# A change to a kernel

A Trainium2 kernel in Tile for eight cores. Each change is traced through the code before it is run; then its result is given, and at the end why.

## The inputs

From the reference program:

~~~python
D_MODEL = 1024
BATCH = 1
SEQ = 256
DEPTH = 4
N_MIXERS = 3
N_A = (DEPTH + 2) // 3
N_B = (DEPTH + 1) // 3
N_C = DEPTH // 3
D_RNN = 1280
A_HEADS = 16
A_HEAD_DIM = D_RNN // A_HEADS
A_CONV = 4
LRU_C = 8.0
D_SGU = D_MODEL
SGU_CHUNK = 128
SGU_GROUPS = 8
SGU_GROUP_DIM = D_SGU // SGU_GROUPS
D_CONV = D_MODEL
C_CONV = 3
D_FF = 4 * D_MODEL
EPS = 1e-6
kernel_name = "hybrid_rglru_sgu_shortconv_trunk"
_drawn_inputs = setup_float32
def setup_float32(seed: int = 0) -> dict:
    key = jax.random.key(0)
    ks = jax.random.split(key, 24)
    f32 = jnp.float32
    def w(k, shape, fan_in):
        return jax.random.normal(k, shape, f32) * (fan_in ** -0.5)
    def gain(k, shape):
        return 1.0 + 0.1 * jax.random.normal(k, shape, f32)
    def bias(k, shape, scale=0.1):
        return scale * jax.random.normal(k, shape, f32)
    a_c = jax.random.uniform(ks[11], (N_A, D_RNN), f32, minval=0.9, maxval=0.999)
    a0 = a_c ** (1.0 / LRU_C)
    a_lambda = jnp.log(a0) - jnp.log1p(-a0)
    return {
        "x": jax.random.normal(ks[0], (BATCH, SEQ, D_MODEL), f32),
        "norm_mix_g": gain(ks[1], (DEPTH, D_MODEL)),
        "norm_mlp_g": gain(ks[2], (DEPTH, D_MODEL)),
        "final_norm_g": gain(ks[3], (D_MODEL,)),
        "a_w_in": w(ks[4], (N_A, D_MODEL, 2 * D_RNN), D_MODEL),
        "a_conv_w": w(ks[5], (N_A, A_CONV, D_RNN), A_CONV),
        "a_conv_b": bias(ks[6], (N_A, D_RNN)),
        "a_gate_a_w": w(ks[7], (N_A, A_HEADS, A_HEAD_DIM, A_HEAD_DIM), A_HEAD_DIM),
        "a_gate_a_b": bias(ks[8], (N_A, D_RNN)),
        "a_gate_x_w": w(ks[9], (N_A, A_HEADS, A_HEAD_DIM, A_HEAD_DIM), A_HEAD_DIM),
        "a_gate_x_b": bias(ks[10], (N_A, D_RNN)),
        "a_lambda": a_lambda,
        "a_w_out": w(ks[12], (N_A, D_RNN, D_MODEL), D_RNN),
        "b_w_in": w(ks[13], (N_B, D_MODEL, 2 * D_SGU), D_MODEL),
        "b_norm_g": gain(ks[14], (N_B, D_SGU)),
        "b_w_s": w(ks[15], (N_B, SGU_GROUPS, SGU_CHUNK, SGU_CHUNK), SGU_CHUNK),
        "b_s_bias": gain(ks[16], (N_B, SGU_GROUPS, SGU_CHUNK)),
        "b_w_out": w(ks[17], (N_B, D_SGU, D_MODEL), D_SGU),
        "c_w_in": w(ks[18], (N_C, D_MODEL, 3 * D_CONV), D_MODEL),
        "c_conv_w": w(ks[19], (N_C, C_CONV, D_CONV), C_CONV),
        "c_w_out": w(ks[20], (N_C, D_CONV, D_MODEL), D_CONV),
        "mlp_w1": w(ks[21], (DEPTH, D_MODEL, D_FF), D_MODEL),
        "mlp_w2": w(ks[22], (DEPTH, D_FF, D_MODEL), D_FF),
    }
def setup_float32(seed=0):
    import zlib
    import numpy as np
    out = dict(_drawn_inputs(seed))
    spreads = {}
    factors = {'a_gate_a_b': 4.762}
    for name, (base, spread) in spreads.items():
        noise = np.random.default_rng([zlib.crc32(name.encode()), seed]).standard_normal(out[name].shape)
        drawn = base * np.exp(spread * noise) if base else spread * noise
        out[name] = __import__('jax').numpy.asarray(drawn.astype(out[name].dtype))
    for name, factor in factors.items():
        out[name] = (out[name] * factor).astype(out[name].dtype)
    return out
def setup_inputs():
    return {k: jnp.asarray(v).astype(jnp.bfloat16) for k, v in setup_float32(0).items()}
~~~

## The kernel

This version passes the check below.

~~~python
import concourse.bass as bass
import concourse.tile as tile
from concourse import mybir
BF = mybir.dt.bfloat16
F32 = mybir.dt.float32
ALU = mybir.AluOpType
AF = mybir.ActivationFunctionType
GROUPS = [list(range(8))]
EPS = 1e-6
TINY = 1e-37
LN2 = 0.6931471805599453
D = 1024
C0 = 0.7978845608028654
C1 = 0.044715 * C0
AFTER_RECV = [(3, 4), (4, 2), (4, 4), (2, 1), (2, 4), (2, 2), (0, 0), (0, 0)]
AFTER_GATH = [(2, 8), (0, 0), (4, 4), (1, 2), (2, 3), (0, 0), (0, 0), (0, 0)]
MESH = ("core_a", "core_b", "hbm")
def input_shard_spec():
    return {
        "a_conv_w": (None, None, MESH),
        "a_conv_b": (None, MESH),
        "a_gate_a_w": (None, MESH, None, None),
        "a_gate_a_b": (None, MESH),
        "a_gate_x_w": (None, MESH, None, None),
        "a_gate_x_b": (None, MESH),
        "a_lambda": (None, MESH),
        "a_w_out": (None, MESH, None),
        "b_norm_g": (None, MESH),
        "b_w_s": (None, MESH, None, None),
        "b_s_bias": (None, MESH, None),
        "b_w_out": (None, MESH, None),
        "c_conv_w": (None, None, MESH),
        "c_w_out": (None, MESH, None),
        "mlp_w1": (None, None, MESH),
        "mlp_w2": (None, MESH, None),
    }
class Trunk:
    def __init__(self, tc, ins, outs):
        self.tc, self.nc, self.ins, self.out = tc, tc.nc, ins, outs[0]
    def build(self, const, wts, work, xps, zps, ops):
        self.const, self.wts, self.work = const, wts, work
        self.xps, self.zps, self.ops = xps, zps, ops
        self.recv = [[const.tile([128, D], BF, name=f"recv{s}{h}") for h in range(2)] for s in range(4)] * 2
        self.gath = [[const.tile([128, 8, 128], BF, name=f"gath{s}{h}") for h in range(2)] for s in range(4)] * 2
        self.rbc = {s: [const.tile([128, 8, 16], F32, name=f"rbc{s}{h}") for h in range(2)] for s in (2, 4, 6)}
        self.vst = [const.tile([128, 8], F32, name=f"vst{h}") for h in range(2)]
        shared = [t[:] for row in self.recv[:4] + self.gath[:4] + list(self.rbc.values()) for t in row]
        shared += [t[:] for t in self.vst]
        n_sems = 16 + 17 + 6 + 2
        ET = mybir.EngineType
        order = [ET.PE, ET.DVE, ET.Activation, ET.Pool, ET.SP]
        with self.tc.collective(replica_groups=GROUPS, shared_outs=shared, sems=n_sems) as cc:
            self.cc, self.sem_i = cc, 0
            with self.tc.manual_schedule(engines=set(order)):
                self.start()
                self.run()
    def run(self):
        def adv(g, n=1):
            for _ in range(n):
                next(g, None)
        def mix(*turns):
            for g, n in zip(turns[::2], turns[1::2]):
                adv(g, n)
        def unit(g, prev, late=False):
            mix(g, 2, prev, 2, g, 1)
            if late:
                adv(g, 99)
            mix(prev, 1, g, 99)
        a0, a1 = [self.mixer_a(0, 0, h) for h in range(2)]
        adv(a0)
        self.first_rb(0)
        self.first_rb(1)
        self.params_a()
        adv(a0)
        self.params_lam()
        mix(a0, 3, a1, 1, a0, 1, a1, 1, a0, 2, a1, 1, a0, 2, a1, 1, a0, 1, a1, 2)
        self.warm(2)
        mix(a1, 1, a0, 99)
        self.late_gains()
        mix(a1, 1)
        o = self.own(0, 0, "M")
        self.warm(7)
        mix(o, 2, a1, 1)
        self.warm(4)
        mix(a1, 99, o, 1)
        o, m = self.own(0, 1, "M"), self.mlp(1, 0, 0)
        mix(m, 1, o, 2, m, 2, o, 1)
        adv(m, 99)
        self.late_constants()
        self.late_diags()
        unit(self.mlp(1, 0, 1), self.own(1, 0, "B"))
        b0, b1 = [self.mixer_b(2, h) for h in range(2)]
        o = self.own(1, 1, "B")
        adv(b0)
        self.warm(4)
        mix(b0, 1, o, 1, b0, 1, o, 1)
        self.warm(3)
        mix(b0, 1, o, 1)
        self.warm(2)
        adv(b0)
        self.load_more(5)
        mix(b1, 1, b0, 2)
        self.warm(3)
        mix(b1, 1, b0, 1, b1, 1, b0, 2, b1, 1, b0, 99, b1, 1)
        self.warm(4)
        mix(b1, 3)
        o = self.own(2, 0, "M")
        mix(o, 2, b1, 2)
        self.warm(1)
        mix(b1, 99, o, 1)
        unit(self.mlp(3, 1, 0), self.own(2, 1, "M"), True)
        unit(self.mlp(3, 1, 1), self.own(3, 0, "C"))
        unit(self.mixer_c(4, 0), self.own(3, 1, "C"))
        self.warm(1)
        unit(self.mixer_c(4, 1), self.own(4, 0, "M"), True)
        unit(self.mlp(5, 2, 0), self.own(4, 1, "M"), True)
        unit(self.mlp(5, 2, 1), self.own(5, 0, "A"))
        a0, a1 = [self.mixer_a(6, 1, h) for h in range(2)]
        o = self.own(5, 1, "A")
        mix(a0, 4, o, 2)
        self.warm(1)
        mix(a0, 2, o, 1, a0, 1)
        self.load_more(8)
        self.warm(3)
        mix(a1, 1)
        self.warm(1)
        mix(a1, 1, a0, 1, a1, 1, a0, 1, a1, 1, a0, 2, a1, 2, a0, 99)
        self.warm(5)
        mix(a1, 2)
        o = self.own(6, 0, "M")
        mix(o, 2, a1, 1)
        self.warm(7)
        mix(a1, 99, o, 1)
        unit(self.mlp(7, 3, 0), self.own(6, 1, "M"), True)
        o = self.finish(0)
        unit(self.mlp(7, 3, 1), o)
        adv(o, 99)
        adv(self.finish(1), 99)
    def send(self, dst, src, **pat):
        cc = self.cc
        sem = cc.sems[self.sem_i]
        self.sem_i += 1
        inc = cc.remote_dma_broadcast_einops(dst, src, remote_sem=sem, **pat)
        cc.wait_inc(sem, inc, acquire=[dst])
    def slices(self, name, l, n, width, parts, step):
        t = self.wts.tile([128, 8, len(parts), width], BF, name=name + str(l))
        out = []
        for part in parts:
            src = self.ins[n][l][:, bass.ds(self.pid * width + part * step, width)].rearrange("(k p) c -> p k c", p=128)
            for k in range(0, 8, 4):
                out.append((t[:, k:k + 4, parts.index(part), :], src[:, k:k + 4, :]))
        return t, out
    def rows(self, name, src, n, p, cut=1):
        t = self.wts.tile([p, n, src.shape[-1]], BF, name=name)
        v = src.rearrange("(k p) c -> p k c", p=p)
        return t, [(t[:, k:k + cut, :], v[:, k:k + cut, :]) for k in range(0, n, cut)]
    def weights(self):
        ins = self.ins
        self.pid = self.nc.sync.partition_id()
        self.w_a_in, self.w_a_out, self.w1, self.w2 = [], [], [], []
        loads = {}
        for l in range(2):
            t, p = self.slices("wain", l, "a_w_in", 160, (1, 0), 1280)
            self.w_a_in.append(t)
            t, q = self.rows(f"waout{l}", ins["a_w_out"][l], 2, 80)
            self.w_a_out.append(t)
            loads["A%d" % l] = p + q
        for l in range(4):
            t, p = self.rows(f"w1{l}", ins["mlp_w1"][l], 8, 128, 1 if l else 2)
            self.w1.append(t)
            t, q = self.rows(f"w2{l}", ins["mlp_w2"][l], 4, 128)
            self.w2.append(t)
            if l:
                q = [(d[:, :, n * 512:n * 512 + 512], v[:, :, n * 512:n * 512 + 512]) for d, v in q for n in range(2)]
            loads["M%d" % l] = p + q
        self.w_b_in, p = self.slices("wbin", 0, "b_w_in", 128, (0, 1), 1024)
        self.w_b_out, q = self.rows("wbout", ins["b_w_out"][0], 1, 128)
        loads["B"] = p + q
        self.w_c_in, p = self.slices("wcin", 0, "c_w_in", 128, (1, 2, 0), 1024)
        self.w_c_out, q = self.rows("wcout", ins["c_w_out"][0], 1, 128)
        loads["C"] = p + q
        return loads
    def load(self, pieces):
        for dst, src in pieces:
            self.nc.sync.dma_start(out=dst, in_=src)
    def load_more(self, n):
        part, self.later = self.later[:n], self.later[n:]
        if part:
            d = part[0][0]
            self.nc.gpsimd.memset(d[0:1, 0:1] if len(d.shape) == 2 else d[0:1, 0:1, 0:1], 0.0)
            self.load(part)
    def start(self):
        nc, ins, C, work = self.nc, self.ins, self.const, self.work
        x = ins["x"][0]
        loads = self.weights()
        self.later = loads["B"] + loads["M1"] + loads["C"] + loads["M2"] + loads["A1"] + loads["M3"]
        nc.scalar.preload_act_table_set("natural_log_exp_and_others")
        x_in = []
        p1 = C.tile([32, 128], BF, name="par1")
        p2 = [C.tile([16, 80], BF, name="par2"), C.tile([4, 80], BF, name="par2b")]
        self.par8 = C.tile([80, 20], F32, name="par8T")
        self.dg = C.tile([81, 2, 8, 80], BF, name="dga")
        p3 = C.tile([44, 128], BF, name="par3")
        self.gw = C.tile([81, 2, 2, 2, 80], BF, name="gatew")
        for h in range(2):
            t = C.tile([128, D], BF, name=f"xin{h}")
            nc.scalar.dma_start(out=t[:], in_=x[h * 128:(h + 1) * 128, :])
            x_in.append(t)
            if h == 0:
                nc.scalar.dma_start(out=p1[:], in_=ins["norm_mix_g"].rearrange("l (b p) -> (l b) p", p=128))
        self.load(loads["A0"][0:2])
        x_own = C.tile([16, 2, D], BF, name="xown")
        self.load(loads["A0"][2:])
        for h in range(2):
            nc.sync.dma_start(out=x_own[:, h, :], in_=x[bass.ds(self.pid * 16 + h * 128, 16), :])
        for o, n, src in ((0, 32, ins["norm_mlp_g"].rearrange("l (b p) -> (l b) p", p=128)), (32, 8, ins["final_norm_g"].rearrange("(b p) -> b p", p=128)),
                          (40, 1, ins["b_norm_g"][:, :]), (41, 3, ins["c_conv_w"][0])):
            nc.sync.dma_start(out=p3[o:o + n, :], in_=src)
        self.load(loads["M0"])
        ws_in = C.tile([128, 128], BF, name="wsin")
        sb_row = C.tile([1, 128], BF, name="sbrow")
        self.late_in = (p3, ws_in, sb_row)
        nc.sync.dma_start(out=ws_in[:], in_=ins["b_w_s"][0, 0])
        nc.sync.dma_start(out=sb_row[:], in_=ins["b_s_bias"][0])
        nc.vector.memset(self.dg[:, 1], 0.0)
        self.load_gates(nc.sync, 1)
        idf = C.tile([128, 128], F32, name="identf")
        nc.gpsimd.memset(idf[:], 1.0)
        nc.gpsimd.affine_select(out=idf[:], in_=idf[:], pattern=[[-1, 128]], compare_op=ALU.is_equal, fill=0.0, base=0, channel_multiplier=1)
        nc.gpsimd.dma_start(out=p2[0][:], in_=ins["a_conv_w"].rearrange("l t (h p) -> (l t h) p", p=80))
        nc.gpsimd.dma_start(out=p2[1][:], in_=ins["a_lambda"].rearrange("l (h p) -> (l h) p", p=80))
        nc.gpsimd.memset(self.dg[:, 0], 0.0)
        self.load_gates(nc.gpsimd, 0)
        V = nc.vector
        zeros = C.tile([128, 128], BF, name="zerosb")
        V.memset(zeros[:], 0.0)
        self.zeros = C.tile([128, 512], BF, name="zeros5")
        V.memset(self.zeros[:], 0.0)
        self.spare = self.xps.tile([128, 512], F32, name="spare")
        self.warm(5)
        self.onesm = C.tile([128, 128], BF, name="onesm")
        V.memset(self.onesm[:], 1.0 / D)
        self.onesb = C.tile([1, 128], BF, name="onesb")
        V.memset(self.onesb[:], 1.0)
        idb = C.tile([128, 128], BF, name="identb")
        V.tensor_copy(idb[:], idf[:])
        self.idf, self.idb = idf, idb
        self.sel = C.tile([128, 16], F32, name="self32")
        V.tensor_reduce(out=self.sel[:], in_=idf[:].rearrange("p (r t) -> p t r", r=8), axis=mybir.AxisListType.X, op=ALU.add)
        self.selb = C.tile([128, 16], BF, name="selb")
        V.tensor_copy(self.selb[:], self.sel[:])
        self.sel_cur = [self.selb, self.selb]
        self.xr = [C.tile([81, 2, 260], BF, name=f"xr{l}") for l in range(2)]
        self.hs = [C.tile([80, 2, 256], F32, name=f"hs{l}") for l in range(2)]
        self.pc = C.tile([128, 258], BF, name="pc")
        self.xc = [C.tile([81, 2, 128], BF, name=f"xc{h}") for h in range(2)]
        V.memset(self.xr[0][:], 1.0)
        V.memset(self.xr[0][0:80, :, 0:3], 0.0)
        for t in self.xc:
            V.memset(t[:], 1.0)
        self.p2 = p2
        ps = self.zps.tile([128, 128], F32, name="z")
        nc.tensor.matmul(ps[:, 0:32], p1[:], idb[0:32, 0:32], start=True, stop=True)
        self.warm(1)
        self.g_mix = C.tile([128, 32], F32, name="gmix")
        V.tensor_copy(self.g_mix[:], ps[:, 0:32])
        self.h_cur, self.rb_cur, rstd = [], [], []
        for h in range(2):
            ms = C.tile([128, 1], F32, name=f"ms{h}")
            nc.scalar.activation(self.w1[3][:, 0:2, :], x_in[h][:].rearrange("p (a b) -> p a b", a=2), AF.Square, scale=1.0 / 32.0, accum_out=ms[:])
            self.rsqrt(ms[:], ms[:])
            rstd.append(ms)
        for h in range(2):
            hT = work.tile([128, D], BF, name="snd")[:].rearrange("p (b t) -> p b t", b=8)
            for n in range(2):
                ps = self.ops.tile([128, 4, 128], F32, name="o")
                for j in range(4):
                    b = n * 4 + j
                    nc.tensor.matmul(ps[:, j, :], x_in[h][:, b * 128:(b + 1) * 128], idb[:], start=True, stop=True)
                V.tensor_tensor(out=hT[:, n * 4:n * 4 + 4, :], in0=ps[:], in1=self.g_mix[:, n * 4:n * 4 + 4].unsqueeze(2).to_broadcast([128, 4, 128]), op=ALU.mult)
            self.h_cur.append(hT)
            self.warm(2 - h)
        self.rstd0 = rstd
        self.params_taps()
        xp = self.xps.tile([128, 2, 8, 16], F32, name="xp")
        self.xp = [xp[:, h] for h in range(2)]
        nc.tensor.matmul(xp[:], zeros[:], self.zeros[:, 0:256], start=True, stop=True)
        self.xp_init = x_own
    def params_taps(self):
        nc, idb = self.nc, self.idb
        ps = self.zps.tile([128, 128], F32, name="z")
        nc.tensor.matmul(ps[0:80, 0:16], self.p2[0][:], idb[0:16, 0:16], start=True, stop=True)
        nc.scalar.activation(self.par8[:, 0:16], ps[0:80, 0:16], AF.Copy)
        self.diag_a(nc.gpsimd, 0)
    def params_a(self):
        nc, idb = self.nc, self.idb
        ps = self.zps.tile([128, 128], F32, name="z")
        nc.tensor.matmul(ps[0:80, 0:4], self.p2[1][:], idb[0:4, 0:4], start=True, stop=True)
        nc.scalar.activation(self.par8[:, 16:20], ps[0:80, 0:4], AF.Copy)
    def params_lam(self):
        nc, C, V = self.nc, self.const, self.nc.vector
        lam = self.par8[:, 16:20]
        t = C.tile([80, 4], F32, name="lamt")
        t2 = C.tile([80, 4], F32, name="lamt2")
        nc.scalar.activation(t[:], lam, AF.Abs)
        nc.scalar.activation(t[:], t[:], AF.Exp, scale=-1.0)
        nc.scalar.activation(t[:], t[:], AF.Ln, bias=1.0)
        V.tensor_scalar(out=t2[:], in0=lam, scalar1=-1.0, scalar2=0.0, op0=ALU.mult, op1=ALU.max)
        V.tensor_tensor(out=t[:], in0=t[:], in1=t2[:], op=ALU.add)
        V.tensor_scalar(out=t[:], in0=t[:], scalar1=16.0, scalar2=1e-37, op0=ALU.mult, op1=ALU.max)
        self.lnc = C.tile([80, 4], F32, name="lnc")
        nc.scalar.activation(self.lnc[:], t[:], AF.Ln)
    def first_rb(self, h):
        ps = self.zps.tile([128, 128], F32, name="z")
        self.nc.tensor.matmul(ps[:], self.rstd0[h][:].to_broadcast([128, 128]), self.idf[:], start=True, stop=True)
        rb = self.work.tile([128, 8, 16], F32, name="rb0")
        self.nc.vector.tensor_copy(rb[:].rearrange("p r t -> p (r t)"), ps[:])
        self.rb_cur.append(rb)
    def load_gates(self, q, l):
        for g, nm in enumerate(("a", "x")):
            q.dma_start(out=self.gw[0:80, l, g, :, :], in_=self.ins[f"a_gate_{nm}_w"][l].rearrange("h i j -> i h j"))
            q.dma_start(out=self.gw[80:81, l, g, :, :], in_=self.ins[f"a_gate_{nm}_b"][l:l + 1].rearrange("o (h j) -> o h j", h=2))
        q.dma_start(out=self.dg[80:81, l, 6:8, :], in_=self.ins["a_conv_b"][l:l + 1].rearrange("o (h j) -> o h j", h=2))
    def init_xp(self, h):
        nc = self.nc
        x_own = self.xp_init
        for b in range(8):
            nc.tensor.matmul(self.xp[h][:, b, :], x_own[:, h, b * 128:(b + 1) * 128], self.idb[0:16, 0:16], start=False, stop=True, skip_group_check=True)
    def warm(self, n):
        for _ in range(n):
            self.nc.tensor.matmul(self.spare[:], self.zeros[:, 0:128], self.zeros[:], start=True, stop=True)
    def diag_a(self, eng, l):
        eng.tensor_tensor(
            out=self.dg[0:80, l], in0=self.idb[0:80, 0:80].unsqueeze(1).to_broadcast([80, 8, 80]),
            in1=self.par8[:, l * 8:l * 8 + 8].unsqueeze(2).to_broadcast([80, 8, 80]), op=ALU.mult)
    def late_gains(self):
        ps = self.zps.tile([128, 128], F32, name="z")
        self.nc.tensor.matmul(ps[:, 0:44], self.late_in[0][:], self.idb[0:44, 0:44], start=True, stop=True)
        self.par = self.const.tile([128, 44], F32, name="parT")
        self.nc.vector.tensor_copy(self.par[:], ps[:, 0:44])
    def late_diags(self):
        nc, C, idb = self.nc, self.const, self.idb
        self.dc = C.tile([128, 3, 128], BF, name="dgc")
        nc.gpsimd.tensor_tensor(
            out=self.dc[:], in0=idb[:].unsqueeze(1).to_broadcast([128, 3, 128]),
            in1=self.par[:, 41:44].unsqueeze(2).to_broadcast([128, 3, 128]), op=ALU.mult)
        self.diag_a(nc.gpsimd, 1)
    def late_constants(self):
        nc, C, V, idb = self.nc, self.const, self.nc.vector, self.idb
        nc.gpsimd.memset(self.xr[1][:], 1.0)
        nc.gpsimd.memset(self.xr[1][0:80, :, 0:3], 0.0)
        nc.gpsimd.memset(self.pc[:, 0:2], 0.0)
        _, ws_in, sb_row = self.late_in
        ps = self.zps.tile([128, 128], F32, name="z")
        nc.tensor.matmul(ps[:], ws_in[:], idb[:], start=True, stop=True)
        self.wsT = C.tile([128, 128], BF, name="wsT")
        V.tensor_copy(self.wsT[:], ps[:])
        nc.gpsimd.affine_select(out=self.wsT[:], in_=self.wsT[:], pattern=[[1, 128]], compare_op=ALU.is_ge, fill=0.0, base=0, channel_multiplier=-1)
        ps = self.zps.tile([128, 128], F32, name="z")
        nc.tensor.matmul(ps[:], self.onesb[:], sb_row[:], start=True, stop=True)
        self.sbias = C.tile([128, 128], F32, name="sbias")
        V.tensor_copy(self.sbias[:], ps[:])
    def rsqrt(self, out, in_, p=128):
        nc = self.nc
        nc.scalar.activation(out, in_, AF.Ln, bias=EPS)
        nc.scalar.activation(out, out, AF.Exp, scale=-0.5)
    def hblk(self, h, b):
        t = self.h_cur[h]
        return t[:, b, :]
    def rb(self, h, p=128, n=1):
        v = self.rb_cur[h][0:p].rearrange("p r t -> p (r t)")
        return v if n == 1 else v.unsqueeze(1).to_broadcast([p, n, 128])
    def project(self, s, h, lhs, rhs):
        nc = self.nc
        snd = self.work.tile([128, D], BF, name="snd")
        ps = [self.ops.tile([128, 512], F32, name="o") for _ in range(2)]
        last = len(lhs) - 1
        first = range(max(1, len(lhs) // 2))
        rest = range(len(first), len(lhs))
        for ks in (first, rest):
            for n in range(2):
                if n and len(lhs) == 1 and ks is first:
                    yield
                for k in ks:
                    nc.tensor.matmul(ps[n][:], lhs[k], rhs(k, slice(n * 512, (n + 1) * 512)), start=k == 0, stop=k == last)
            if ks is first and len(lhs) == 4:
                yield
        nc.vector.tensor_copy(snd[:, 0:512], ps[0][:])
        nc.scalar.activation(snd[:, 512:1024], ps[1][:], AF.Copy)
        self.send(self.recv[s][h][:], snd[:], rearrange="R (S t) f -> S (R t) f")
        self.load_more(AFTER_RECV[s][h])
    def own(self, s, h, nxt):
        nc, work = self.nc, self.work
        xp, r = self.xp[h], self.recv[s][h]
        for b in range(8):
            nc.tensor.matmul(xp[:, b, :], r[:, b * 128:(b + 1) * 128], self.sel_cur[h][:], start=False, stop=True, skip_group_check=True)
        yield
        layer = (s + 1) // 2
        g = self.par[:, 8 * layer:8 * layer + 8] if nxt == "M" else self.g_mix[:, 8 * layer:8 * layer + 8]
        xg = work.tile([128, 8, 16], BF, name="xg")
        nc.vector.tensor_tensor(out=xg[:], in0=xp[:], in1=g.unsqueeze(2).to_broadcast([128, 8, 16]), op=ALU.mult)
        self.send(self.gath[s][h][:], xg[:].rearrange("p b t -> p (b t)"), repeat="R p f -> S p R f")
        self.load_more(AFTER_GATH[s][h])
        self.h_cur[h] = self.gath[s][h][:].rearrange("p r (b t) -> p b r t", b=8)
        sq = work.tile([128, 8, 16], BF, name="sq")
        nc.scalar.activation(sq[:], xp[:], AF.Square)
        yield
        st = self.stats(sq)
        if nxt == "M":
            ri = work.tile([128, 16], F32, name="ri")
            nc.vector.tensor_scalar(out=ri[:], in0=st, scalar1=EPS, scalar2=None, op0=ALU.add)
            nc.vector.reciprocal(out=ri[:], in_=ri[:])
            self.scale_sel(h, ri)
        else:
            rs = work.tile([128, 16], F32, name="rs")
            self.rsqrt(rs[:], st)
            self.send(self.rbc[s + 1][h][:], rs[:], repeat="R p f -> S p R f")
            self.rb_cur[h] = self.rbc[s + 1][h]
            if nxt == "C":
                self.scale_sel(h, rs)
            else:
                self.sel_cur[h] = self.selb
    def stats(self, sq):
        st = self.zps.tile([128, 16], F32, name="z")
        for b in range(8):
            self.nc.tensor.matmul(st[:], self.onesm[:], sq[:, b, :], start=b == 0, stop=b == 7)
        return st[:]
    def scale_sel(self, h, f):
        t = self.work.tile([128, 16], BF, name="selx")
        self.nc.vector.tensor_tensor(out=t[:], in0=self.sel[:], in1=f[:], op=ALU.mult)
        self.sel_cur[h] = t
    def gelu_poly(self, t, x):
        self.nc.vector.scalar_tensor_tensor(out=t, in0=t, scalar=C0 / C1, in1=x, op0=ALU.add, op1=ALU.mult)
    def mlp(self, s, l, h):
        nc = self.nc
        hid = self.work.tile([128, 4, 128], BF, name="hid")
        for f in range(0, 4, 2):
            ps = self.zps.tile([128, 2, 128], F32, name="z")
            for j in range(2):
                for k in range(8):
                    nc.tensor.matmul(ps[:, j, :], self.w1[l][:, k, (f + j) * 128:(f + j + 1) * 128], self.hblk(h, k), start=k == 0, stop=k == 7)
            r = self.work.tile([128, 2, 128], F32, name="relu")
            nc.scalar.activation(r[:], ps[:], AF.Relu)
            if f:
                yield
            nc.vector.tensor_tensor(out=hid[:, f:f + 2, :], in0=ps[:], in1=r[:], op=ALU.mult)
            if not f:
                yield
        yield from self.project(s, h, [hid[:, k, :] for k in range(4)], lambda k, c: self.w2[l][:, k, c])
    def mixer_a(self, s, l, h):
        nc, work = self.nc, self.work
        w = self.w_a_in[l]
        V, S = nc.vector, nc.scalar
        xr, hs, o = self.xr[l], self.hs[l], h * 128
        def tile(name):
            return work.tile([80, 2, 128], F32, name=name)
        def bank():
            return self.zps.tile([80, 2, 128], F32, name="z")
        def proj(z, part, hd):
            for k in range(8):
                nc.tensor.matmul(z, w[:, k, part, hd * 80:(hd + 1) * 80], self.hblk(h, k), start=k == 0, stop=k == 7)
        zx, cv = [bank(), bank()], []
        for hd in range(2):
            proj(zx[hd][:, 0, :], 0, hd)
        yield
        for hd in range(2):
            V.tensor_tensor(out=xr[0:80, hd, 3 + o:131 + o], in0=zx[hd][:, 0, :], in1=self.rb(h, 80), op=ALU.mult)
            cv.append(bank())
            for tap in range(4):
                nc.tensor.matmul(cv[hd][:, 0, :], self.dg[:, l, tap * 2 + hd, :], xr[:, hd, o + tap:o + tap + 128], start=tap == 0, stop=tap == 3)
            if hd == 0:
                zg = bank()
            proj(zg[:, hd, :], 1, hd)
        yield
        xc = self.xc[h]
        for hd in range(2):
            V.tensor_copy(xc[0:80, hd, :], cv[hd][:, 0, :])
        yield
        q = self.zps.tile([80, 2, 2, 128], F32, name="z")
        for g in range(2):
            for hd in range(2):
                nc.tensor.matmul(q[:, g, hd, :], self.gw[:, l, g, hd, :], xc[:, hd, :], start=True, stop=True)
        e = work.tile([80, 3, 2, 128], F32, name="a_e")
        sg = work.tile([80, 2, 2, 128], F32, name="a_sg")
        ww, a, m, lo = tile("a_w"), tile("a_a"), tile("a_m"), tile("a_lo")
        for g in range(2):
            S.activation(e[:, g], q[:, g], AF.Exp, scale=-1.0)
        yield
        gx, gt = tile("a_gx"), tile("a_gt")
        V.tensor_tensor(out=gx[:], in0=zg[:], in1=self.rb(h, 80, 2), op=ALU.mult)
        nc.gpsimd.tensor_tensor(out=gt[:], in0=gx[:], in1=gx[:], op=ALU.mult)
        yield
        S.activation(e[:, 0], e[:, 0], AF.Ln, bias=1.0)
        yield
        for hd in range(2):
            S.activation(ww[:, hd, :], e[:, 0, hd, :], AF.Exp, scale=-1.0, bias=self.lnc[:, l * 2 + hd:l * 2 + hd + 1])
        S.activation(e[:, 1], e[:, 1], AF.Ln, bias=1.0)
        self.gelu_poly(gt[:], gx[:])
        V.scalar_tensor_tensor(out=lo[:], in0=ww[:], scalar=2.0, in1=ww[:], op0=ALU.subtract, op1=ALU.mult)
        yield
        S.activation(m[:], ww[:], AF.Exp, scale=-1.0, bias=LN2)
        S.activation(sg[:, 0], e[:, 1], AF.Exp, scale=-1.0)
        nc.gpsimd.tensor_tensor(out=sg[:, 0], in0=sg[:, 0], in1=xc[0:80], op=ALU.mult)
        S.activation(e[:, 2], gt[:], AF.Exp, scale=-2.0 * C1)
        V.scalar_tensor_tensor(out=m[:], in0=m[:], scalar=2.0, in1=lo[:], op0=ALU.subtract, op1=ALU.min)
        yield
        S.activation(m[:], m[:], AF.Ln, scale=-0.5, bias=TINY)
        S.activation(e[:, 2], e[:, 2], AF.Ln, bias=1.0)
        S.activation(m[:], m[:], AF.Exp, scale=0.5)
        V.tensor_tensor(out=lo[:], in0=sg[:, 0], in1=m[:], op=ALU.mult)
        S.activation(sg[:, 1], e[:, 2], AF.Exp, scale=-1.0)
        nc.gpsimd.tensor_tensor(out=gt[:], in0=sg[:, 1], in1=gx[:], op=ALU.mult)
        S.activation(a[:], ww[:], AF.Exp, scale=-0.5)
        yield
        if s == 0:
            self.init_xp(h)
        y = work.tile([80, 2, 128], BF, name="a_y")
        for hd in range(2):
            init = 0.0 if h == 0 else hs[:, hd, o - 1:o]
            V.tensor_tensor_scan(out=hs[:, hd, o:o + 128], data0=a[:, hd, :], data1=lo[:, hd, :], initial=init, op0=ALU.mult, op1=ALU.add)
        yield
        for hd in range(2):
            V.tensor_tensor(out=y[:, hd, :], in0=hs[:, hd, o:o + 128], in1=gt[:, hd, :], op=ALU.mult)
        yield
        yield from self.project(s, h, [y[:, k, :] for k in range(2)], lambda k, c: self.w_a_out[l][:, k, c])
    def mixer_b(self, s, h):
        nc, work = self.nc, self.work
        w = self.w_b_in
        z = [self.zps.tile([128, 128], F32, name="z") for _ in range(2)]
        for part in (1, 0):
            for k in range(8):
                nc.tensor.matmul(z[part][:], w[:, k, part, :], self.hblk(h, k), start=k == 0, stop=k == 7)
        yield
        x = work.tile([128, 2, 128], F32, name="b_x")
        t = work.tile([128, 2, 128], F32, name="b_t")
        v = work.tile([128, 128], BF, name="b_v")
        u = work.tile([128, 128], F32, name="b_u")
        def gelu(part, out):
            nc.vector.tensor_tensor(out=x[:, part], in0=z[part][:], in1=self.rb(h), op=ALU.mult)
            nc.scalar.activation(t[:, part], x[:, part], AF.Square)
            yield
            self.gelu_poly(t[:, part], x[:, part])
            nc.scalar.activation(t[:, part], t[:, part], AF.Exp, scale=-2.0 * C1)
            nc.scalar.activation(t[:, part], t[:, part], AF.Ln, bias=1.0)
            yield
            nc.scalar.activation(t[:, part], t[:, part], AF.Exp, scale=-1.0)
            nc.vector.tensor_tensor(out=out[:], in0=t[:, part], in1=x[:, part], op=ALU.mult)
        yield from gelu(1, v)
        yield
        sq = work.tile([128, 128], BF, name="b_sq")
        nc.scalar.activation(sq[:], v[:], AF.Square)
        ss = self.zps.tile([128, 1], F32, name="z")
        nc.tensor.matmul(ss[:], sq[:], self.onesm[:, 0:1], start=True, stop=True)
        sv = work.tile([128, 1], F32, name="b_sv")
        nc.vector.tensor_copy(sv[:], ss[:])
        self.send(self.vst[h][:], sv[:], repeat="R p f -> S p (R f)")
        vt = self.zps.tile([128, 128], F32, name="z")
        nc.tensor.matmul(vt[:], v[:], self.idb[:], start=True, stop=True)
        yield
        rest = gelu(0, u)
        next(rest)
        yield
        next(rest)
        yield
        rv = work.tile([128, 1], F32, name="b_rv")
        nc.vector.tensor_reduce(out=rv[:], in_=self.vst[h][:], axis=mybir.AxisListType.X, op=ALU.add)
        self.rsqrt(rv[:], rv[:])
        vs = work.tile([128, 128], BF, name="b_vs")
        nc.vector.tensor_scalar(out=vs[:], in0=vt[:], scalar1=rv[:], scalar2=None, op0=ALU.mult)
        mx = self.zps.tile([128, 128], F32, name="z")
        nc.tensor.matmul(mx[:], vs[:], self.wsT[:], start=True, stop=True)
        yield
        next(rest, None)
        yield
        m = work.tile([128, 128], F32, name="b_m")
        nc.vector.scalar_tensor_tensor(out=m[:], in0=mx[:], scalar=self.par[:, 40:41], in1=self.sbias[:], op0=ALU.mult, op1=ALU.add)
        y = work.tile([128, 128], BF, name="b_y")
        nc.vector.tensor_tensor(out=y[:], in0=m[:], in1=u[:], op=ALU.mult)
        yield
        yield from self.project(s, h, [y[:]], lambda k, c: self.w_b_out[:, 0, c])
    def mixer_c(self, s, h):
        nc, work = self.nc, self.work
        w, o = self.w_c_in, h * 128
        z = []
        for part in range(3):
            ps = self.zps.tile([128, 128], F32, name="z")
            for k in range(8):
                nc.tensor.matmul(ps[:], w[:, k, part, :], self.hblk(h, k), start=k == 0, stop=k == 7)
            z.append(ps)
        gc, xv, gb = z
        self.warm(1)
        yield
        t = work.tile([128, 128], F32, name="c_t")
        nc.vector.tensor_tensor(out=t[:], in0=self.rb(h), in1=self.rb(h), op=ALU.mult)
        nc.vector.tensor_tensor(out=t[:], in0=gc[:], in1=t[:], op=ALU.mult)
        nc.vector.tensor_tensor(out=self.pc[:, 2 + o:130 + o], in0=xv[:], in1=t[:], op=ALU.mult)
        gbs = work.tile([128, 128], F32, name="c_gb")
        nc.scalar.activation(gbs[:], gb[:], AF.Copy)
        cv = self.zps.tile([128, 128], F32, name="z")
        for tap in range(3):
            nc.tensor.matmul(cv[:], self.dc[:, tap, :], self.pc[:, o + tap:o + tap + 128], start=tap == 0, stop=tap == 2)
        y = work.tile([128, 128], BF, name="c_y")
        nc.vector.tensor_tensor(out=y[:], in0=cv[:], in1=gbs[:], op=ALU.mult)
        yield
        yield from self.project(s, h, [y[:]], lambda k, c: self.w_c_out[:, 0, c])
    def finish(self, h):
        nc, work = self.nc, self.work
        xp, r = self.xp[h], self.recv[7][h]
        for b in range(8):
            nc.tensor.matmul(xp[:, b, :], r[:, b * 128:(b + 1) * 128], self.sel_cur[h][:], start=False, stop=True, skip_group_check=True)
        yield
        sq = work.tile([128, 8, 16], BF, name="sq")
        nc.scalar.activation(sq[:], xp[:], AF.Square)
        xg = work.tile([128, 8, 16], BF, name="xg")
        nc.vector.tensor_tensor(out=xg[:], in0=xp[:], in1=self.par[:, 32:40].unsqueeze(2).to_broadcast([128, 8, 16]), op=ALU.mult)
        yield
        st = self.zps.tile([16, 1], F32, name="z")
        for b in range(8):
            nc.tensor.matmul(st[:], sq[:, b, :], self.onesm[:, 0:1], start=b == 0, stop=b == 7)
        rs = work.tile([16, 1], F32, name="frs")
        self.rsqrt(rs[:], st[:], 16)
        yield
        yo = work.tile([16, D], BF, name="fyo")
        g = self.gath[7][h][:].rearrange("p r f -> p (r f)")
        ps = [self.ops.tile([128, 512], F32, name="o") for _ in range(2)]
        for b in range(8):
            nc.tensor.matmul(ps[b // 4][0:16, b % 4 * 128:(b % 4 + 1) * 128], xg[:, b, :], self.idb[:], start=True, stop=True)
        nc.scalar.activation(yo[:, 0:512], ps[0][0:16, :], AF.Copy, scale=rs[:])
        nc.vector.tensor_scalar(out=yo[:, 512:1024], in0=ps[1][0:16, :], scalar1=rs[:], scalar2=None, op0=ALU.mult)
        out = self.out[0, h * 128:(h + 1) * 128, :]
        if h == 0:
            self.send(g, yo[:], repeat="R t f -> S (R t) f")
            nc.sync.dma_start(out=out, in_=g)
            self.warm(3)
        else:
            for n, q in enumerate((nc.sync, nc.scalar)):
                c = slice(n * 512, (n + 1) * 512)
                self.send(g[:, c], yo[:, c], repeat="R t f -> S (R t) f")
                q.dma_start(out=out[:, c], in_=g[:, c])
def kernel(tc, ins, outs):
    trunk = Trunk(tc, ins, outs)
    with (
        tc.sbuf_pool(name="const", bufs=1) as const,
        tc.sbuf_pool(name="wts", bufs=1) as wts,
        tc.sbuf_pool(name="work", bufs=2) as work,
        tc.psum_pool(name="xps", bufs=1) as xps,
        tc.psum_pool(name="zps", bufs=4) as zps,
        tc.psum_pool(name="ops", bufs=2) as ops,
    ):
        trunk.build(const, wts, work, xps, zps, ops)
~~~

## The check

Each version is built for the chip and then run in the instruction-level simulator with its race detector on. The run must end, and the outputs must be finite and agree with the reference within bounds. A version can fail by a data race, a semaphore race, a deadlock, NaN or inf, wrong values, a read of memory that it has not written, or a refusal by the build. The simulator fills memory that was never written with NaN and refuses most reads of bytes that still belong to an earlier tile. Tile gives a tile its slot at its first write; tiles of one tag take their slots in the order in which the code first writes them, while other ready work may be reordered; a deadlock over slots is found when the kernel is built.

## Change 1, to the kernel above

~~~diff
--- before.py
+++ after.py
@@ -62,7 +62,7 @@
             for g, n in zip(turns[::2], turns[1::2]):
                 adv(g, n)
         def unit(g, prev, late=False):
-            mix(g, 2, prev, 2, g, 1)
+            mix(g, 2, prev, 3, g, 1)
             if late:
                 adv(g, 99)
             mix(prev, 1, g, 99)
@@ -73,18 +73,18 @@
         self.params_a()
         adv(a0)
         self.params_lam()
-        mix(a0, 3, a1, 1, a0, 1, a1, 1, a0, 2, a1, 1, a0, 2, a1, 1, a0, 1, a1, 2)
+        mix(a0, 3, a1, 1, a0, 1, a1, 1, a0, 1, a1, 1, a0, 1, a1, 2)
         self.warm(2)
-        mix(a1, 1, a0, 99)
+        mix(a0, 2, a1, 1, a0, 99)
         self.late_gains()
-        mix(a1, 1)
+        mix(a1, 2)
         o = self.own(0, 0, "M")
         self.warm(7)
-        mix(o, 2, a1, 1)
+        mix(o, 3)
         self.warm(4)
         mix(a1, 99, o, 1)
         o, m = self.own(0, 1, "M"), self.mlp(1, 0, 0)
-        mix(m, 1, o, 2, m, 2, o, 1)
+        mix(m, 1, o, 3, m, 2, o, 1)
         adv(m, 99)
         self.late_constants()
         self.late_diags()
@@ -93,21 +93,21 @@
         o = self.own(1, 1, "B")
         adv(b0)
         self.warm(4)
-        mix(b0, 1, o, 1, b0, 1, o, 1)
+        mix(b0, 2, o, 2)
         self.warm(3)
-        mix(b0, 1, o, 1)
+        mix(b0, 1, o, 1, b0, 1, o, 1, b0, 1, b1, 1)
+        self.load_more(5)
+        mix(b0, 2, b1, 1, b0, 1)
+        self.warm(3)
+        mix(b1, 1, b0, 1, b1, 1, b0, 99)
         self.warm(2)
-        adv(b0)
-        self.load_more(5)
-        mix(b1, 1, b0, 2)
-        self.warm(3)
-        mix(b1, 1, b0, 1, b1, 1, b0, 2, b1, 1, b0, 99, b1, 1)
+        adv(b1)
         self.warm(4)
-        mix(b1, 3)
+        mix(b1, 2)
         o = self.own(2, 0, "M")
-        mix(o, 2, b1, 2)
+        mix(o, 2, b1, 3)
         self.warm(1)
-        mix(b1, 99, o, 1)
+        mix(b1, 99, o, 2)
         unit(self.mlp(3, 1, 0), self.own(2, 1, "M"), True)
         unit(self.mlp(3, 1, 1), self.own(3, 0, "C"))
         unit(self.mixer_c(4, 0), self.own(3, 1, "C"))
@@ -117,20 +117,18 @@
         unit(self.mlp(5, 2, 1), self.own(5, 0, "A"))
         a0, a1 = [self.mixer_a(6, 1, h) for h in range(2)]
         o = self.own(5, 1, "A")
-        mix(a0, 4, o, 2)
+        mix(a0, 4, o, 2, a0, 1, o, 1)
         self.warm(1)
-        mix(a0, 2, o, 1, a0, 1)
+        mix(o, 1, a0, 1)
         self.load_more(8)
         self.warm(3)
-        mix(a1, 1)
-        self.warm(1)
-        mix(a1, 1, a0, 1, a1, 1, a0, 1, a1, 1, a0, 2, a1, 2, a0, 99)
+        mix(a1, 2, a0, 1, a1, 1, a0, 1, a1, 1, a0, 2, a1, 1, a0, 99)
         self.warm(5)
         mix(a1, 2)
         o = self.own(6, 0, "M")
         mix(o, 2, a1, 1)
-        self.warm(7)
-        mix(a1, 99, o, 1)
+        self.warm(6)
+        mix(a1, 99, o, 2)
         unit(self.mlp(7, 3, 0), self.own(6, 1, "M"), True)
         o = self.finish(0)
         unit(self.mlp(7, 3, 1), o)
@@ -402,6 +400,7 @@
         self.send(self.gath[s][h][:], xg[:].rearrange("p b t -> p (b t)"), repeat="R p f -> S p R f")
         self.load_more(AFTER_GATH[s][h])
         self.h_cur[h] = self.gath[s][h][:].rearrange("p r (b t) -> p b r t", b=8)
+        yield
         sq = work.tile([128, 8, 16], BF, name="sq")
         nc.scalar.activation(sq[:], xp[:], AF.Square)
         yield
@@ -565,6 +564,7 @@
         rv = work.tile([128, 1], F32, name="b_rv")
         nc.vector.tensor_reduce(out=rv[:], in_=self.vst[h][:], axis=mybir.AxisListType.X, op=ALU.add)
         self.rsqrt(rv[:], rv[:])
+        yield
         vs = work.tile([128, 128], BF, name="b_vs")
         nc.vector.tensor_scalar(out=vs[:], in0=vt[:], scalar1=rv[:], scalar2=None, op0=ALU.mult)
         mx = self.zps.tile([128, 128], F32, name="z")
@@ -611,6 +611,7 @@
         yield
         sq = work.tile([128, 8, 16], BF, name="sq")
         nc.scalar.activation(sq[:], xp[:], AF.Square)
+        yield
         xg = work.tile([128, 8, 16], BF, name="xg")
         nc.vector.tensor_tensor(out=xg[:], in0=xp[:], in1=self.par[:, 32:40].unsqueeze(2).to_broadcast([128, 8, 16]), op=ALU.mult)
         yield
~~~

### Trace

1. Hunks in order.
 - `unit`: `prev` advances 3 instead of 2 before `g, 1`.
 - Opening of `run`: new interleave of a0, a1, own(0,0), own(0,1) and mlp(1,0,0). Touches tag "z" (4 slots), `xp`, `par`.
 - B section: b0, b1, own(1,1), own(2,0) reordered; `load_more(5)` moved.
 - A layer 1: a0, a1, own(5,1), own(6,0) reordered; one `warm` call removed, another 7→6.
 - `own`: a yield before `sq`. `mixer_b`: a yield after `self.rsqrt(rv[:], rv[:])`. `finish`: a yield after the `sq` activation.
 - No new instruction, tile, shape or index. Only issue order, semaphore numbering and the number of `warm` matmuls can change.

2. Turn counts.
 - `own` now has 4 turns: matmuls; xg, gath send and `h_cur`; sq; stats and `sel_cur`/`rb_cur`.
 - `mixer_a` has 12: zx; xr, cv, zg; xc; q; gx; Ln; ww; m; Ln and a; scan; y; project (no yield inside for two lhs).
 - `mixer_b` has 13: z; gelu v in three; ss and vt; gelu u part 1; part 2; rv; vs and mx; gelu u end; m and y; project in two.
 - `mlp` has 4, `mixer_c` 4, `finish` 5.
 The question is whether any generator is left unfinished, or any name is read before its turn sets it.

3. Opening, "z" slots. A new "z" tile is safe with at most 3 others that still have later uses.
 - a0 turn 1: zx0, zx1 live. `first_rb` twice and `params_a` each add one and read it at once: peak 3. Turn 2 leaves cv0, cv1, zg.
 - `mix(a0, 3, ...)`: turn 3 frees both cv; turn 4 adds q beside zg and reads it; turn 5 reads zg. Live 0.
 - a1 turn 1: 2 live. a0 turn 6. a1 turn 2: 3 live. a0 turn 7 allocates no z. a1 turn 3: zg only. a0 turn 8. a1 turns 4, 5: q beside zg, then 0.
 - `mix(a0, 2, a1, 1, a0, 99)`: a0 turns 9 and 10, a1 turn 6, a0 turns 11 and 12. `late_gains` adds one tile and reads it.
 The peak never exceeds 4 slots.

4. Does own(0,0) read `xp[0]`, `par` or recv too early? `init_xp(0)` runs in a0 turn 10, and the `self.send` to `recv[0][0]` in a0 turn 12. `late_gains()` comes before `mix(o, 3)`. a1 then stands at 5+1+2 = 8 turns; `a1, 99` runs turns 9 to 12, with `init_xp(1)` in turn 10, and `o, 1` is the fourth turn. So own(0,0) finishes and sets `sel_cur[0]`.
 `sq` precedes a1's turn 9 on ScalarE. It waits on PE, which waits on a remote send every core issued earlier; no a1 result is needed, so no cycle forms.

5. `xp` halves share one bank. DVE reads `xp[0]` in turn 2, ACT in turn 3, then PE writes `xp[1]`. Concurrent access to one bank and quadrant raises a collision, per the Trainium skill's PSUM page. Both halves are views of one tile, whose same-bank accesses by two engines are serialized in program order. The later `sq` is another tracked access, so an edge is drawn for it.

6. a1's scan reads `hs[:, hd, o - 1:o]` in turn 10; a0's scan was issued in its turn 10, earlier. For layer 1 below, a0 turn 10 also comes before a1 turn 10.

7. own(0,1) and mlp(1,0,0): m1 needs `h_cur[0]`, set in own(0,0) turn 2. Then o1–o3, m2 (one z live), m3, o4, m4. `unit(mlp(1,0,1), own(1,0))`: m1 m2, o1 o2 o3, m3, o4, m4. o4 sets `rb_cur[0]`. At o4 the z of m2 has been read in m3.

8. B section, z.
 - b0 turn 1: 2 live. Turn 2 reads z[1]; `rb_cur[0]` exists. Turn 3, then o1 o2 (`h_cur[1]` set). b0 turn 4, o3.
 - b0 turn 5: ss read, vt kept: z[0], vt live. o4 stats: third, read. `rb_cur[1]` set.
 - b0 turn 6 reads z[0]; vt live. b1 turn 1: two more, 3 live.
 - b0 turns 7, 8: no z, vt still live. b1 turn 2 frees one. b0 turn 9: vt read, then mx, beside b1's z[0].
 - b1 3, b0 10, b1 4, b0 11–13. Live: b1's z[0].
 - b1 turn 5: ss, vt; turns 6, 7. own(2,0) o1 o2; b1 8, 9, 10; `b1, 99` gives 11–13; `o, 2` gives o3 o4.
 Everything finishes within 4 slots. Vst is sent in turn 5 and read in turn 8, on both halves.

9. Could vst and rbc sends swapping order break semaphores? b0's vst send now precedes own(1,1)'s rbc send. `self.sem_i` counts at build, each send takes its own semaphore, and every core runs one program; the total is still 41. No semaphore is shared.

10. Weight loads. `later` holds 5+16+7+16+6+16 = 66 pieces. Running totals: 3, 5 (B complete), 9, 17, 21 (M1 complete), 23, then `load_more(5)` 28 (C complete), b0 32, own(2,0) 36, b1 40, own(2,1) 44 (M2), s=3 gives 50 (A1), s=4 gives 61, s=5 gives 65, `load_more(8)` 66. Each group is complete before its reader; `load_more(5)` still precedes b0's project.

11. Remaining units. mixer_c(4,0): c1 3 z, c2 reads gc, xv, gb before cv; o1–o3, c3, o4, c4. `rb_cur[1]` is set in o4, before mixer_c(4,1). own(4,0) reads `recv[4][0]`, sent in c4. Late units finish `g` before o4; project does not read `sel_cur`, so that is immaterial.

12. A layer 1: a0 1–4 (zg live), o1 o2, a0 5, o3, o4 (stats; `rb_cur[1]`), a0 6; a1 1, 2 (3 live); a0 7; a1 3; a0 8; a1 4; a0 9, 10; a1 5; a0 11, 12; a1 6, 7; own(6,0) o1 o2; a1 8, then 9–12; o3 o4. All close. Removed `warm` calls write only `spare`, which nothing reads.

13. `finish(0)` in `unit`: f1 f2 f3, m3, f4, m4, then f5 from `adv(o, 99)`. Its ops tiles follow mlp's copies.

14. Two-slot work tags. "selx": own(2,0) turn 4 takes the slot last read in own(1,0) turn 1; own(3,0) reads its old one in turn 1 before writing anew. "snd": a0's project follows the last read of hT0. "b_x", "b_t", "a_e" have one tile per half. Shared `recv`/`gath` reuse keeps its send-receive chain, since first matmuls still precede the next gath send.

15. Weighing: no fault followed. The riskiest new access is b1's two z tiles beside b0's vt; `in0=vt[:]` is issued before mx's matmul and closes it. The forecast is a pass, with residual risk in builder ordering of the sends.

Verdict before the run: it passes the check (chance of passing: 91 in 100).

### Result

The version passed the check.

## Why change 1 passed

A near version deadlocked:

~~~text
concourse.bass_interp.DeadlockException: Deadlock detected!
Tile o_1976 (needed by I-1978, InstMatmult from kernel.py::627) is waiting for a slot of tag 'o' (without tag= or offset=, a tile's tag is its name) of pool 'ops' (bufs=2); all of that tag's slots are held by o_1969, o_1970.
If the tiles on a line above must be live at the same time, raise bufs= for their tag or give some of them another tag.
Core 0, ins I-1979, InstMatmult from kernel.py::627 deadlocked waiting for instruction I-1978, InstMatmult from kernel.py::627 to start in instruction I-1979
[cut]
~~~

From that version to this one:

~~~diff
--- before.py
+++ after.py
@@ -612,4 +612,5 @@
         sq = work.tile([128, 8, 16], BF, name="sq")
         nc.scalar.activation(sq[:], xp[:], AF.Square)
+        yield
         xg = work.tile([128, 8, 16], BF, name="xg")
         nc.vector.tensor_tensor(out=xg[:], in0=xp[:], in1=self.par[:, 32:40].unsqueeze(2).to_broadcast([128, 8, 16]), op=ALU.mult)
~~~

The tight place is the tag `o` of `ops`, which has `bufs=2`. With `mix(g, 2, prev, 3, g, 1)`, the third turn of `mlp(7, 3, 1)` opens both `o` tiles in `project` and yields before `nc.vector.tensor_copy(snd[:, 0:512], ps[0][:])` and the ScalarE copy read them. Then `mix(prev, 1, ...)` gives `finish(0)` its fourth turn.

With the added `yield`, that turn is `st` and `rs`, which takes a `z` slot. The two `o` tiles of `finish` come in turn five, from `adv(o, 99)`, after `g, 99` has issued both copies.

Without the `yield`, `finish` has four turns, and the fourth holds the `yo` matmuls. They precede on TensorE the remaining `project` matmuls that the copies need, so the slots can never come free. The message fits: `o_1976`, needed by the matmul I-1978, waits while `o_1969` and `o_1970` hold all slots. It names line 627: the diff's header puts the `sq` tile at line 612, so line 627 of the near version is the `yo` matmul of `finish`. It does not name the code behind the holders, but in the issue order above the only `o` tiles not yet read at that turn are the two of `project`.

The rule is the message's: a tile waits while all slots of its tag are held. In the kernel before change 1, `prev, 2` left the `yo` turn outside `unit`.

On a chip. No chip run of this version is shown, and a pass in the simulator leaves that open.

The trace in hindsight. The forecast was right. Step 13 decided it: "f1 f2 f3, m3, f4, m4, then f5", with the `o` tiles after mlp's copies; a recount agrees. It did not say that one turn fewer would deadlock.

Step 15 is false in "The riskiest new access is b1's two z tiles beside b0's vt": that point holds 3 of 4 `z` slots, and at `mx` one of b1's two is already free. The place without slack was the pair of `o` slots.

The other counts hold on recount: turns 4, 12, 13, 4, 4 and 5, 41 semaphores, 66 load pieces. The pass settles, for the checker, the doubt about "builder ordering of the sends".

To carry over. When the turn counts of interleaved generators change, recount which turn of each opens tiles of a shared PSUM tag, and, where the tag has too few slots for the tiles of both, check that the other generator's copies out of its slots are issued before that turn.
